# Two-layer transformer backbone: gated linear attention, latent attention, FFN, mixture of experts

A Trainium2 kernel in Tile, and a series of changes to it. Each change is traced through the code, then its result is given.

The kernel runs two layers over feature-major activations `xT`: gated linear attention and latent attention in each, then a dense feed-forward block in layer 0 and an eight-expert block in layer 1. Shift, scale and gate vectors for two conditioning vectors are kept in `modT[layer]`, 48 columns by 2, and are computed chunk by chunk (four columns each) by generators that are advanced between other work so that their weight loads overlap it. In `ffn` the 22 hidden tiles go in three parts, each with a gate and up loop followed by a down loop that adds into `xT` under the gate `g2`. Precise products use a high and a low float32r half and three TensorE matmuls into PSUM banks, while VectorE, ScalarE and GpSimd do the splits, norms and activations. Tiles come from tagged pools with a fixed number of slots, and tracked accesses in program order produce the semaphores.

## The inputs

The reference program's inputs, by name, type and shape:

~~~text
x: float32 [1, 256, 1024]
c: float32 [1, 1024]
ctx: float32 [1, 256, 1024]
c_ctx: float32 [1024]
w_mod: float32 [2, 1024, 6144]
b_mod: float32 [2, 6144]
ln1_g: float32 [2, 1024]
ln2_g: float32 [2, 1024]
w_in: float32 [2, 1024, 2016]
w_gla_g2: float32 [2, 2, 16, 256]
b_gla_g2: float32 [2, 2, 256]
gla_norm_g: float32 [2, 128]
mla_q_norm_g: float32 [2, 256]
w_uq: float32 [2, 256, 768]
mla_kv_norm_g: float32 [2, 128]
w_ukv: float32 [2, 128, 1024]
w_out: float32 [2, 1024, 1024]
ffn_w_gate: float32 [1, 1024, 2816]
ffn_w_up: float32 [1, 1024, 2816]
ffn_w_down: float32 [1, 2816, 1024]
router_w: float32 [1, 1024, 8]
exp_w_gate: float32 [1, 8, 1024, 3584]
exp_w_up: float32 [1, 8, 1024, 3584]
exp_w_down: float32 [1, 8, 3584, 1024]
final_norm_g: float32 [1024]
~~~

## The kernel

This version passes the check below. Parts that the changes do not touch are left out, as marked.

~~~python
from contextlib import ExitStack
import numpy as np
import concourse.bass as bass
import concourse.tile as tile
from concourse import mybir
from concourse._compat import with_exitstack
F32 = mybir.dt.float32
F32R = mybir.dt.float32r
U8 = mybir.dt.uint8
U32 = mybir.dt.uint32
I32 = mybir.dt.int32
AF = mybir.ActivationFunctionType
ALU = mybir.AluOpType
AX = mybir.AxisListType
PSUM = bass.MemoryType.PSUM
P = 128
KD = 8
EPS = 1e-6
BS = [64, 32, 16, 8, 4, 2, 1]
NLEV = len(BS)
SCALE = 192.0 ** -0.5
FT0 = 22
PARTS = [(0, 8), (8, 8), (16, 6)]
NE = 8
NCH = 7
LOGEXP = "natural_log_exp_and_others"
(C_O32, C_ID, C_BC, C_ONE, C_S32, C_M256, C_M128, C_PERM, C_DUP, C_DUPS, C_COS, C_SIN, C_END) = (
    0, 32, 160, 672, 800, 832, 864, 896, 1024, 1152, 1280, 1536, 1792)
M_TRI, M_IOTA, M_FOLD, M_SLOT, M_END = 0, 128, 488, 496, 500
NS, MORE = 96, 1
V_BM, V_LN1, V_LN2, V_FIN, V_GLA, V_QN, V_KVN, V_C, V_END = 0, 96, 112, 128, 136, 138, 142, 144, 160
G_TM, G_KM, G_MK, G_END = 0, 1920, 2176, 2560
Q_W, K_W, E_W = 64 * NLEV, 64 * (NLEV - 1), 960
@with_exitstack
def backbone(ctx: ExitStack, tc: tile.TileContext, io, out, dbg=None, upto="all"):
    nc = tc.nc
    dbg = dbg or {}
    def dump(name, ap):
        if name in dbg:
            nc.sync.dma_start(dbg[name], ap)
    def pool(stack, name, bufs=1, **kw):
        return stack.enter_context(tc.tile_pool(name=name, bufs=bufs, reuse_waits="tile", **kw))
# ... lines 43 to 47 left out
    def bank(name, tag="pj"):
        return ps.tile([P, 512], F32, tag=tag, name=name, bufs=2)
    def log_exp_set():
        tc.keep_in_program_order(nc.scalar.preload_act_table_set(LOGEXP))
    log_exp_set()
    vec = cst.tile([P, V_END], F32, name="vec")
    nc.sync.dma_start(vec, io["vecs"])
    cf = cst.tile([P, C_END], F32, name="cf")
    nc.sync.dma_start(cf[:, :C_ID], io["cst"][:, :C_ID])
    ident = cf[:, C_ID:C_ID + P]
    one = cst.tile([P, 1], F32, name="one")
    nc.vector.memset(one, 1.0)
    eps = cst.tile([P, 1], F32, name="eps")
    nc.vector.memset(eps, EPS)
    def x_tile(name):
        return xp.tile([P, KD, 512], F32, tag="x", name=name)
    modT = [cst.tile([P, 48, 2], F32, name=f"modT{i}") for i in range(2)]
    lnneg = cst.tile([P, 40], F32, name="lnneg")
    nc.vector.tensor_scalar(lnneg, vec[:, V_LN1:V_GLA], -0.5, None, op0=ALU.mult)
    gneg = cst.tile([P, 8], F32, name="gneg")
    nc.vector.tensor_scalar(gneg, vec[:, V_GLA:V_C], -0.5, None, op0=ALU.mult)
    cs = cst.tile([P, KD, 38], F32, name="cs")
    nc.gpsimd.memset(cs, 0.0)
    sg = cst.tile([P, 16], F32, name="sg")
    def log_sigmoid(o, x):
        nc.scalar.activation(o, x, AF.Abs)
        nc.scalar.activation(o, o, AF.Exp, scale=-1.0)
        nc.scalar.activation(o, o, AF.Ln, bias=one)
        nc.vector.scalar_tensor_tensor(o, x, 0.0, o, op0=ALU.min, op1=ALU.subtract)
    cvec = vec[:, V_C:V_END]
    log_sigmoid(sg, cvec)
    nc.scalar.activation(sg, sg, AF.Exp)
    nc.vector.tensor_mul(cs[:, :, 6:8], cvec.rearrange("p (v k) -> p k v", v=2), sg.rearrange("p (v k) -> p k v", v=2))
    def mm3(o, ah, al, bh, bl, first, last):
        nc.tensor.matmul(o, ah, bh, start=first, stop=False)
        nc.tensor.matmul(o, ah, bl, start=False, stop=False)
        pe_last[:] = [nc.tensor.matmul(o, al, bh, start=False, stop=last).ins]
    def split(src, hi, lo, eng=None):
        nc.scalar.activation(hi, src, AF.Copy)
        (eng or nc.vector).tensor_sub(lo, src, hi.bitcast(F32))
    def rstd_of(ms, n, tp, tag, preload=False):
        ln = tp.tile([P, n], F32, tag="n1", name=f"ln_{tag}", bufs=1)
        if preload:
            log_exp_set()
        ins = nc.scalar.activation(ln, ms, AF.Ln, bias=eps)
        if preload:
            tc.keep_in_program_order(ins)
        y = tp.tile([P, n], F32, tag="n2", name=f"y_{tag}", bufs=1)
        moe_in["exp"] = nc.scalar.activation(y, ln, AF.Exp, scale=-0.5).ins
        a = tp.tile([P, n], F32, tag="n1", name=f"a_{tag}", bufs=1)
        nc.vector.scalar_tensor_tensor(a, ms, EPS, y, op0=ALU.add, op1=ALU.mult)
        nc.vector.tensor_mul(a, a, y)
        r = tp.tile([P, n], F32, tag="n3", name=f"r_{tag}", bufs=1)
        nc.vector.scalar_tensor_tensor(r, a, -3.0, y, op0=ALU.add, op1=ALU.mult)
        return r
    def token_sums(sq, nt, n, col, tag):
        q = n // 4
        st_ = bank(f"st_{tag}", "t0")[:, :q]
        for k in range(nt):
            s = sq(k)
            for j in range(4):
                nc.tensor.matmul(st_[32 * j:32 * j + 32], cf[:, col:col + 32], s[:, q * j:q * j + q],
                                 start=k == 0, stop=k == nt - 1)
        return st_
    def token_rs(st_, tp, tag, preload=False):
        q = st_.shape[1]
        rq = rstd_of(st_, q, tp, tag, preload)
        bc = bank(f"ms_{tag}", "t0")[:, :4 * q]
        for j in range(4):
            nc.tensor.matmul(bc[:, q * j:q * j + q], cf[:, C_BC + P * j:C_BC + P * j + P], rq, start=True, stop=True)
        return bc
    def x_sums(xT, tag, sq):
        def square(k):
            s = sq(k)
            if k % 2:
                nc.scalar.activation(s, xT[:, k], AF.Square)
            else:
                nc.vector.tensor_mul(s, xT[:, k], xT[:, k])
            return s
        return token_sums(square, KD, 512, C_O32, tag)
    def x_rs(st_, r, tp, tag, preload=False):
        nc.scalar.activation(r, token_rs(st_, tp, tag, preload), AF.Copy)
        return r
    def scales(layer, which, later=False):
        a = cst.tile([P, 8, 2], F32, tag="A", name=f"A{layer}{which}", bufs=2)
# ... lines 133 to 135 left out
        def fill_in(h):
            nc.vector.scalar_tensor_tensor(a[:, h], m[:, o + 8 + h.start:o + 8 + h.stop, :], 1.0,
                                           ln[:, h, None].to_broadcast([P, 4, 2]), op0=ALU.add, op1=ALU.mult)
# ... lines 139 to 143 left out
    def hl_tiles(name):
        hi = [hm.tile([P, 4, 512], F32R, tag="hi", name=f"{name}hi{i}", bufs=2) for i in range(2)]
        lo = [hm.tile([P, 4, 512], F32R, tag="lo", name=f"{name}lo{i}", bufs=2) for i in range(2)]
        def at(tiles):
            get = lambda k: tiles[k // 4][:, k % 4]
            get.whole = tiles
            return get
        return at(hi), at(lo)
    def modulated(xT, n, rs, a, b, hi, lo, tp, tag, ks=range(KD)):
        for k in ks:
            f = tp.tile([P, 512], F32, tag="f", name=f"f_{tag}{k}", bufs=5)
            ws = [slice(256 * s, 256 * s + 256) for s in range(n // 256)]
            if k % 2:
                nc.gpsimd.tensor_mul(f[:, :n], xT[:, k, :n], rs)
                for s, w in enumerate(ws):
                    nc.scalar.activation(f[:, w], f[:, w], AF.Identity, bias=b[:, k, s:s + 1], scale=a[:, k, s:s + 1])
                split(f[:, :n], hi(k)[:, :n], lo(k)[:, :n])
                continue
            for s, w in enumerate(ws):
                nc.vector.scalar_tensor_tensor(f[:, w], xT[:, k, w], a[:, k, s:s + 1], rs[:, w],
                                               op0=ALU.mult, op1=ALU.mult)
                nc.scalar.activation(hi(k)[:, w], f[:, w], AF.Identity, bias=b[:, k, s:s + 1])
                nc.vector.scalar_tensor_tensor(lo(k)[:, w], f[:, w], b[:, k, s:s + 1], hi(k)[:, w].bitcast(F32),
                                               op0=ALU.add, op1=ALU.subtract)
    right = ExitStack()
    mraw, pe_last = [], []
    moe_in = {}
    pre = ExitStack()
    glc = pool(pre, "glc")
    stream = pool(pre, "stream")
    def raw_tile(shape, name):
        return stream.tile(shape, F32, tag="raw", name=name, bufs=2)
    def w_split(src, n, name, eng=None, shape=None):
        hi = stream.tile([P, KD, P], F32R, tag="whi", name=f"{name}h", bufs=2)[:, :n]
        lo = stream.tile([P, KD, P], F32R, tag="wlo", name=f"{name}l", bufs=2)[:, :n]
        if shape:
            hi, lo = (v.rearrange("p (j k) c -> p j k c", **shape) for v in (hi, lo))
        split(src, hi, lo, eng)
        return hi, lo
    def mod_turn(m, chunks):
        layer, c = chunks[0]
        pm = stream.tile([P, 512], F32, tag="pm", name=f"pm{layer}_{c}", bufs=1)
        nc.scalar.activation(pm, m, AF.Copy)
        for s in range(4):
            pe_last[:] = [nc.tensor.transpose(m[:, s * P:(s + 1) * P], pm[:, s * P:(s + 1) * P], ident).ins]
        n = 2 * len(chunks)
        red = stream.tile([P, 4, 8], F32, tag="red", name=f"red{layer}_{c}", bufs=1)[:, :, :n]
        nc.vector.tensor_reduce(red, m.rearrange("p (s j r) -> p s r j", s=4, j=4)[:, :, :n, :], axis=AX.X, op=ALU.add)
        for i, (layer, c) in enumerate(chunks):
            bm = vec[:, V_BM + 48 * layer + 4 * c:V_BM + 48 * layer + 4 * c + 4]
            nc.vector.tensor_add(modT[layer][:, 4 * c:4 * c + 4, :], red[:, :, 2 * i:2 * i + 2],
                                 bm[:, :, None].to_broadcast([P, 4, 2]))
    def mod_group(chunks, src=None, tag="pj"):
        m = bank(f"mod{chunks[0][0]}_{chunks[0][1]}", tag)
        big = src is not None
        for i, (layer, c) in enumerate(chunks):
            at = 6 - 2 * i
            for h in range(2 if big else 4):
                n = 4 if big else 2
                raw = (src or stream).tile([P, n, 512], F32, tag="rm", name=f"rm{layer}_{c}_{h}", bufs=None if big else 2)
                w = io["w_mod"][layer, c]
                if big:
                    nc.sync.dma_start(raw.rearrange("p (h j) f -> p h j f", h=2),
                                      w[2 * h:2 * h + 2].rearrange("h p j f -> p h j f"))
                else:
                    nc.sync.dma_start(raw, w[h])
                for j in range(n):
                    k = n * h + j
                    g = k % 4
                    ins = nc.tensor.matmul(m[32 * g:32 * g + 32, :], cs[:, k, at:at + 32], raw[:, j, :],
                                           start=i == 0 and k < 4, stop=i == len(chunks) - 1 and k >= 4)
            pe_last[:] = [ins.ins]
            yield
        mod_turn(m, chunks)
        yield
    def mod_chunks(layer, groups, src=None):
        for g in groups:
            yield from mod_group([(layer, c) for c in g], src)
    def drain(steps):
        for _ in steps:
            pass
    xT = x_tile("x0")
    for h in range(2):
        nc.sync.dma_start(xT[:, 4 * h:4 * h + 4], io["xT"][:, 4 * h:4 * h + 4])
    nc.sync.dma_start(cf[:, C_ID:C_ONE], io["cst"][:, C_ID:C_ONE])
    rs0 = glc.tile([P, 512], F32, tag="tmr", name="rs0", bufs=1)
    boot = ExitStack()
    start = boot.enter_context(tc.tile_pool(name="start", bufs=6, side=SIDE_R, reuse_waits="tile"))
    x_rs(x_sums(xT, "l0", lambda k: start.tile([P, 512], F32, tag="sq", name=f"sq0{k}", bufs=2)), rs0, start, "l0")
    drain(mod_group([(0, 0), (0, 2)], start, "t2"))
    w_first = []
    def load_first(i):
        w_first.append(raw_tile([P, 2, KD, P], f"rw0_{2 * i}"))
        nc.sync.dma_start(w_first[i], io["w_in"][0, i].rearrange("p (j k c) -> p j k c", j=2, c=P))
    load_first(0)
    tmr = glc.tile([P, 2, E_W], F32R, tag="tmr", name="tmr", bufs=1)
    kmr = glc.tile([P, 2, P], F32R, name="kmr")
    mask = glc.tile([P, 6, 64], U8, name="mask")
    def gla_constants(tp):
        raw = tp.tile([P, G_KM], F32, tag="gcr", name="gcr", bufs=1)
        nc.sync.dma_start(raw, io["gcst"][:, G_TM:G_KM])
        nc.gpsimd.tensor_copy(tmr.rearrange("p a b -> p (a b)"), raw)
        raw = tp.tile([P, G_KM], F32, tag="gcr", name="gcr2", bufs=1)[:, :G_END - G_KM]
        nc.sync.dma_start(raw, io["gcst"][:, G_KM:])
        nc.gpsimd.tensor_copy(kmr.rearrange("p a b -> p (a b)"), raw[:, :G_MK - G_KM])
        nc.gpsimd.tensor_copy(mask.rearrange("p a b -> p (a b)"), raw[:, G_MK - G_KM:])
    def layer_mix(layer, xT, x_src, fill, end, begun=None):
        ctx_on = layer == 0
        NQ = 512 if ctx_on else 256
        with ExitStack() as ll:
            tmp = pool(ll, f"tmp{layer}")
            short = ll.enter_context(ExitStack())
            act = pool(short, f"act{layer}")
            w2 = act.tile([P, 512], F32, tag="w2", name="w2", bufs=1)
            nc.sync.dma_start(w2[64:97], io["w2"][:, layer])
            kc = act.tile([P, 512], F32, tag="kc", name="kc", bufs=1)
            cq = act.tile([P, 2, 512], F32, name="cq")
            ckv = act.tile([P, 512], F32, name="ckv")
# ... lines 262 to 264 left out
            def proj_first():
                oo = [bank(f"pj0_{t}", ("pj", "t1")[t // 2]) for t in range(4)]
                def cut(p_, i):
                    hi, lo = w_split(w_first[p_][:, :, 4 * i:4 * i + 4], KD, f"w0_{p_}{i}", shape=dict(j=2))
                    return [(hi[:, j], lo[:, j]) for j in range(2)]
                def part(w, ts_, i, js):
                    for j in js:
                        k = 4 * i + j
                        for t in ts_:
                            hi, lo = w[t % 2 if len(w) == 2 else t]
                            mm3(oo[t], hi[:, j, :], lo[:, j, :], hhi(k), hlo(k), k == 0, k == KD - 1)
                def ordered(f, *args):
                    with tc.issue_after(pe_last[0]):
                        f(*args)
                second = mod_group([(0, 1), (0, 3)], start, "t2")
                w = cut(0, 0)
                mod_half(range(4))
# ... lines 282 to 296 left out
                def rest():
                    part(w, range(4), 1, range(4))
                    yield from oo
# ... lines 300 to 360 left out
            if layer == 0:
                nc.sync.dma_start(cf[:, C_ONE:], io["cst"][:, C_ONE:])
                with tc.tile_pool(name="gcr", bufs=1, reuse_waits="tile") as gcr:
# ... lines 364 to 370 left out
            with ExitStack() as gl:
                g1p = pool(gl, f"gla{layer}")
                *gates, cross = gla_states(layer, g1p, tmp, kq, vt, kc, w2)
                go = g1p.tile([P, 4, NQ], F32, name=f"go{layer}")
                def latents(i):
                    o = proj(9 + i if i else 5, NQ if i else 512)
                    if i:
                        nc.scalar.activation(cq[:, i - 1, :NQ], o, AF.Copy)
                    else:
                        nc.scalar.activation(ckv, o, AF.Copy)
                        norm_kv()
                    if i == 2:
                        norm_q()
                def sq_of(src, n, tag):
                    s = tmp.tile([P, n], F32, tag="sq", name=f"sq_{tag}", bufs=2)
                    nc.scalar.activation(s, src, AF.Square)
                    return s
                def norm_kv():
                    st_ = token_sums(lambda k: sq_of(ckv, 512, f"ck{layer}"), 1, 512, C_M128, f"ck{layer}")
                    r = token_rs(st_, tmp, f"ck{layer}")
                    nc.vector.scalar_tensor_tensor(ckv, ckv, gneg[:, 6 + layer:7 + layer], r, op0=ALU.mult, op1=ALU.mult)
                def norm_q():
                    st_ = token_sums(lambda k: sq_of(cq[:, k, :NQ], NQ, f"cq{layer}{k}"), 2, NQ, C_M256, f"cq{layer}")
                    r = token_rs(st_, tmp, f"cq{layer}")
                    for k in range(2):
                        g = gneg[:, 2 + 2 * layer + k:3 + 2 * layer + k]
                        nc.vector.scalar_tensor_tensor(cq[:, k, :NQ], cq[:, k, :NQ], g, r, op0=ALU.mult, op1=ALU.mult)
                def out_gate(h):
                    o = proj(12 + h, NQ)
                    s = tmp.tile([P, NQ], F32, tag="f", name=f"sr{layer}_{h}", bufs=2)
                    log_sigmoid(s, o)
                    nc.scalar.activation(s, s, AF.Exp)
                    nc.vector.tensor_mul(go[:, h, :], o, s)
# ... lines 404 to 428 left out
            for t in range(KD):
                w_t = io["w_out"][layer, t // 2]
                if t < 2:
                    raw = stream.tile([P, 1, KD, P], F32, tag="rm", name=f"ro{layer}_{t}", bufs=2)
                    nc.sync.dma_start(raw, w_t[:, t:t + 1])
                elif t % 2 == 0:
# ... lines 435 to 438 left out
                    elif t == 4:
                        raw = glc.tile([P, 2, KD, P], F32, tag="tmr", name=f"ro{layer}_{t}", bufs=1)
# ... lines 441 to 459 left out
    def mla_queries(layer, NQ, m1, tmp, act, kc, cq):
# ... lines 461 to 465 left out
        def rope(dst, sw, tag):
            t = tmp.tile([P, 512], F32, tag="f", name=f"rp{layer}{tag}", bufs=2)[:, :256]
            nc.vector.tensor_mul(t, sw, sinT)
            nc.vector.tensor_mul(dst, dst, cosT)
            nc.vector.tensor_add(dst, dst, t)
        def whole(name):
            return tmp.tile([P, 512], F32, tag="f", name=f"{name}{layer}", bufs=2)
# ... lines 473 to 493 left out
        def queries(h):
            qn = m1.tile([P, 512], F32, tag="eq", name=f"qn{h}", bufs=2)[:, :NQ]
# ... lines 496 to 499 left out
            qa = m1.tile([P, 2, 512], F32R, tag="kz", name=f"qa{h}", bufs=2)[:, :, :NQ]
# ... lines 501 to 505 left out
    def hi_lo(tp, hi_tag, lo_tag, n, name, lo_tp=None):
        return tuple(p_.tile([P, 512], F32R, tag=g, name=f"{name}_{g}", bufs=1)[:, :n]
                     for p_, g in ((tp, hi_tag), (lo_tp or tp, lo_tag)))
    def mla(layer, NQ, m1, tmp, ckv, mhi, mlo, kr, qr, queries, wukv):
# ... lines 510 to 519 left out
        for h in range(4):
# ... lines 521 to 524 left out
            u = tmp.tile([P, 512], F32, tag="sq", name=f"u{layer}_{h}", bufs=2)[:, :NQ]
            for grp in range(2 if ctx_on else 1):
                k0 = 0 if grp == 0 else 2
                nk = 4 - k0
                pth = m1.tile([P, 4, 256], F32R, tag="ek", name=f"pth{layer}_{h}{grp}", bufs=2)
                ptl = m1.tile([P, 4, 256], F32R, tag="qz", name=f"ptl{layer}_{h}{grp}", bufs=2)
                for qi in range(2):
# ... lines 532 to 537 left out
                    mx = tmp.tile([P, 4], F32, tag="mx", name=f"mx{layer}_{h}{q}", bufs=3)
                    nc.vector.reduce_max(mx[:, 0:1], s, axis=AX.X)
                    nc.vector.tensor_scalar(mx[:, 1:2], mx[:, 0:1], -SCALE, None, op0=ALU.mult)
                    pr = tmp.tile([P, 512], F32, tag="f", name=f"pr{layer}_{h}{q}", bufs=2)[:, :nk * P]
# ... lines 542 to 557 left out
    def gla_states(layer, g1, tmp, kq, vt, kc, w2):
        ctx_on = layer == 0
        ghi, glo = {}, {}
        for t in (2, 3, 0, 1):
            ghi[t] = g1.tile([P, 512], F32R, tag=f"gh{t}", name=f"ghi{t}", bufs=1)
            glo[t] = g1.tile([P, 512], F32R, tag=f"gl{t}", name=f"glo{t}", bufs=1)
        pst = g1.tile([P, 4, 2, 2, P], F32, name="pst")
        dps = bank(f"dps{layer}", "t2")
        for t in (2, 3, 0, 1):
# ... lines 567 to 569 left out
            a = tmp.tile([P, 512], F32, tag="sq", name=f"ga{layer}_{t}", bufs=2)
# ... lines 571 to 579 left out
            kt = tmp.tile([P, 512], F32, tag="f", name=f"kt{layer}_{t}", bufs=2)
# ... lines 581 to 595 left out
        dsum = tmp.tile([P, 512], F32, tag="sq", name=f"ds{layer}", bufs=2)
# ... lines 597 to 600 left out
        dec = g1.tile([P, 4, 4], F32, name="dec")
        nc.scalar.activation(dec, dtr.rearrange("p (c t r) -> p c t r", c=4, t=4)[:, :, :, 0], AF.Exp)
        S = {(3, 0): pst[:, 2, :, 0], (2, 1): pst[:, 3, :, 1]}
        for d, t, frm in ((0, 0, 3), (1, 1, 2), (0, 1, 0), (1, 0, 1)):
            src = S[frm, d]
            S[t, d] = dst = g1.tile([P, 2, P], F32, name=f"S{t}{d}")
# ... lines 607 to 609 left out
        cross = [g1.tile([P, P], F32, name=f"cross{hh}") for hh in range(2)]
# ... lines 611 to 613 left out
    def gla_tile(layer, t, g1, tmp, kq, vt, S, ghi, glo, cross):
        ts_ = slice(t * P, t * P + P)
        o = bank(f"o{layer}_{t}", "t2")
        ss = g1.tile([P, 4], F32, tag="ss", name=f"ss{layer}_{t}", bufs=2)
        for p_ in range(2):
            tag = f"{layer}_{t}{p_}"
            q, k = kq[:, 1, p_, ts_], kq[:, 0, p_, ts_]
            eq = g1.tile([P, 2, Q_W], F32, tag="eq", name=f"eq{tag}", bufs=2)
            ek = g1.tile([P, 2, 512], F32, tag="ek", name=f"ek{tag}", bufs=2)
            qz = g1.tile([P, 8, P], F32, tag="qz", name=f"qz{tag}", bufs=2)
            kz = g1.tile([P, 8, P], F32, tag="kz", name=f"kz{tag}", bufs=2)
            nc.gpsimd.tensor_scalar(qz[:, 7], q, 2.0, None, op0=ALU.mult)
            for d in range(2):
# ... lines 627 to 632 left out
                if (t, d) in S:
                    nc.gpsimd.tensor_mul(kz[:, 6 + d], q, ek[:, d, K_W:])
            for lv, b in enumerate(BS):
                for z, x, e in ((qz, q, eq), (kz, k, ek)):
                    if lv < 6 or z is qz:
                        v, x, e = (a_.rearrange(f, b=b, **kw) for a_, f, kw in (
                            (z[:, lv], "p (n s b) -> p n s b", dict(s=2)), (x, "p (n s b) -> p n s b", dict(s=2)),
                            (e[:, :, 64 * lv:64 * lv + 64], "p s (n b) -> p n s b", {})))
                        (nc.gpsimd if z is qz and lv == 6 else nc.vector).tensor_mul(v, x, e)
            for hh in range(2):
                h = 2 * p_ + hh
                r = slice(64 * hh, 64 * hh + 64)
                halves = [slice(64 * i, 64 * i + 64) for i in range(2)]
                w = bank(f"a{tag}{hh}", "t1").rearrange("p (l u) -> p l u", l=8)
                for slot, lv in enumerate((7, 0, 1, 2, 3, 4, 5, 6)):
                    ks = k if lv > 5 else kz[:, lv]
                    for i in range(2):
                        nc.tensor.matmul(w[halves[i], slot], ks[r, halves[i]], qz[r, lv, halves[1 - i if lv == 0 else i]],
                                         start=True, stop=True)
                at = g1.tile([P, 64], F32, tag="at", name=f"at{tag}{hh}", bufs=4)
                nc.scalar.activation(at, w[:, 0], AF.Copy)
                for i in range(2):
                    nc.scalar.activation(cross[hh][halves[i], halves[1 - i]], w[halves[i], 1], AF.Copy)
                for lv in range(1, NLEV):
                    nc.vector.copy_predicated(at, mask[:, lv - 1], w[:, lv + 1])
                oo = o[:, h * P:h * P + P]
                first = True
                for d in range(2):
                    if (t, d) in S:
# ... lines 662 to 664 left out
                for i in range(2):
                    nc.tensor.matmul(oo[halves[i]], at[halves[i]], vt[halves[i], t, h * P:h * P + P], start=False, stop=True)
                junk = tmp.tile([P, P], F32, tag="jk", name=f"jk{tag}{hh}", bufs=1)
                nc.scalar.activation(junk, oo, AF.Square, scale=128.0 ** -0.5, accum_out=ss[:, h:h + 1])
        rs = rstd_of(ss, 4, g1, f"o{layer}_{t}")
        on = tmp.tile([P, 512], F32, tag="sq", name=f"on{layer}_{t}", bufs=2)
        nc.vector.tensor_mul(on.rearrange("p (h v) -> p h v", h=4), o.rearrange("p (h v) -> p h v", h=4),
                             rs[:, :, None].to_broadcast([P, 4, P]))
        def done(go, mhi, mlo):
            tr = bank(f"tr{layer}_{t}", "t2")
            for h in range(4):
                nc.tensor.transpose(tr[:, h * P:h * P + P], on[:, h * P:h * P + P], ident)
            g = go[:, :, ts_]
            nc.vector.scalar_tensor_tensor(g, tr.rearrange("p (h t) -> p h t", h=4), gneg[:, layer:layer + 1], g,
                                           op0=ALU.mult, op1=ALU.mult)
            split(g, mhi.whole[0][:, :, ts_], mlo.whole[0][:, :, ts_], nc.gpsimd)
        return done
    def ffn(xT):
        with ExitStack() as ll:
            fm = ll.enter_context(tc.tile_pool(name="fm", bufs=4, reuse_waits="tile"))
            a2, sh2, g2 = scales(0, 1)
            hhi, hlo = hl_tiles("f")
            with ExitStack() as nl:
                md = pool(nl, "mdf", side=SIDE_R)
                st_ = x_sums(xT, "f", lambda k: md.tile([P, 512], F32, tag="sq", name=f"sqf{k}", bufs=8))
                rs = x_rs(st_, md.tile([P, 512], F32, name="rsf"), md, "f")
                modulated(xT, 512, rs, a2, sh2, hhi, hlo, md, "f")
            fp = pool(ll, "ffn")
            tmp = pool(ll, "ftmp")
            drain(mod_group([(0, 10), (0, 11), (1, 0), (1, 1)], fm))
            steps = mod_chunks(1, ((2, 3, 4, 5), (6, 7, 10, 11)), fm)
            for k0, nk in PARTS:
                ghi = fp.tile([P, KD, 512], F32R, tag="ghi", name=f"ghi{k0}")
                glo = fp.tile([P, KD, 512], F32R, tag="glo", name=f"glo{k0}")
                for t in range(nk):
                    raw = raw_tile([P, 2, KD, P], f"rg{k0 + t}")
                    nc.sync.dma_start(raw, io["w_gu"][k0 + t])
                    oo = []
                    for i in range(2):
                        hi, lo = w_split(raw[:, i], KD, f"g{k0 + t}{i}")
                        o = bank(f"gu{k0 + t}{i}", f"t{i}")
# ... lines 706 to 708 left out
                    s = tmp.tile([P, 512], F32, tag="f", name=f"sg{k0 + t}", bufs=2)
# ... lines 710 to 712 left out
                    next(steps, None)
                for t in range(KD):
                    if t % 2 == 0:
                        raw = raw_tile([P, 2, KD, P], f"rd{k0}_{t}")
                        nc.sync.dma_start(raw[:, :, :nk], io["w_d"][t // 2][:, :, k0:k0 + nk])
                    hi, lo = w_split(raw[:, t % 2, :nk], nk, f"d{k0}_{t}")
                    y = bank(f"yd{k0}_{t}", "t2")
                    for k in range(nk):
                        mm3(y, hi[:, k, :], lo[:, k, :], ghi[:, k, :], glo[:, k, :], k == 0, k == nk - 1)
                    for s in range(2):
                        w = slice(256 * s, 256 * s + 256)
                        nc.vector.scalar_tensor_tensor(xT[:, t, w], y[:, w], g2[:, t, s:s + 1], xT[:, t, w],
                                                       op0=ALU.mult, op1=ALU.add)
            sq = [hm.tile([P, 4, 512], F32, tag="lo", name=f"sq1{i}", bufs=2) for i in range(2)]
            log_exp_set()
            rs = x_rs(x_sums(xT, "l1", lambda k: sq[k // 4][:, k % 4]), glc.tile([P, 512], F32, name="rs1"), tmp, "l1")
            drain(mod_group([(1, 8), (1, 9)], fm, "t1"))
        dump("x1", xT)
        return rs
    def open_moe():
        a2, sh2, g2 = scales(1, 1)
        tok = pool(right, "tok", side=SIDE_R)
        raws = right.enter_context(ExitStack())
        mraw.extend((raws.enter_context(tc.tile_pool(name="mraw", bufs=8, side=SIDE_R, reuse_waits="tile")), raws))
        x = tok.tile([P, 2, 1024], F32, name="xtok")
        mc = tok.tile([P, M_END], F32, name="mc")
        nc.sync.dma_start(mc, io["mcst"])
        wr = tok.tile([P, KD, 32], F32, name="wr")
        nc.sync.dma_start(wr, io["w_r"])
        wsh = tok.tile([P, KD, NE], F32, name="wsh")
        nc.vector.tensor_mul(wsh, wr[:, :, :NE], sh2[:, :, 0:1].to_broadcast([P, KD, NE]))
        csum = tok.tile([P, NE], F32, name="csum")
        nc.vector.tensor_reduce(csum, wsh.rearrange("p k e -> p e k"), axis=AX.X, op=ALU.add)
        nc.vector.tensor_mul(wr, wr, a2[:, :, 0:1].to_broadcast([P, KD, 32]))
        lc = bank("lc", "t2")
        nc.tensor.matmul(lc[:, :NE], cf[:, C_ONE:C_ONE + P], csum, start=True, stop=True)
        lconst = tok.tile([P, NE], F32, name="lconst")
        nc.vector.tensor_copy(lconst, lc[:, :NE])
        lg = bank("lg", "t2")
        ss = tok.tile([P, 2, 5], F32, name="ss")
        moe_in.update(x=x, mc=mc, lg=lg, lconst=lconst, ss=ss, a2=a2, sh2=sh2, g2=g2)
        tb = {}
        def squares(part, src):
            junk = bank(f"junk{part}", "t2").rearrange("p (t c) -> p t c", t=2)
            for t in range(2):
                nc.scalar.activation(junk[:, t, :src.shape[2]], src[:, t], AF.Square, scale=1.0 / 32,
                                     accum_out=ss[:, t, part:part + 1])
        def each(xT, k):
            j = k % 4
            nc.tensor.matmul(lg[32 * j:32 * j + 32, :256], wr[:, k, :], xT[:, k, :256], start=k < 4, stop=k >= 4)
            solo = k >= 6
            kk = 0 if solo else k % 2
            if not kk:
                tb[0] = bank(f"tb{k}", f"t{(k if solo else k // 2) % 2}")
            o = tb[0].rearrange("p (t c) -> p t c", t=2)
            for t in range(2):
                nc.tensor.transpose(o[:, t, kk * P:kk * P + P], xT[:, k, t * P:t * P + P], ident)
            if solo or kk:
                k0 = k - kk
                w = slice(k0 * P, k * P + P)
                if solo:
                    squares(k - 3, o[:, :, :P])
                    nc.vector.tensor_copy(x[:, :, w], o[:, :, :P])
                else:
                    nc.scalar.activation(x[:, :, w], o, AF.Copy)
                    squares(k // 2, x[:, :, w])
        return each
    def moe(xT):
        mr = mraw[0]
        with ExitStack() as ll:
            mp = pool(ll, "moe")
            tmp = pool(ll, "mtmp")
            x, mc, lg, a2, sh2, g2 = (moe_in[n] for n in ("x", "mc", "lg", "a2", "sh2", "g2"))
            ss = moe_in["ss"]
            def token_rstd(i, s, tag, **kw):
                ms = tmp.tile([P, 2], F32, tag="ms", name=f"ms_{tag}", bufs=2)[:, :i]
                nc.vector.tensor_reduce(ms, s, axis=AX.X, op=ALU.add)
                return rstd_of(ms, i, tmp, tag, **kw)
            rs = token_rstd(2, ss, "m")
            rooted = moe_in["exp"]
            lgq = mp.tile([P, 256], F32, name="lgq")
# ... lines 794 to 797 left out
            lgs = mp.tile([P, 2, 8], F32, name="lgs")
# ... lines 799 to 802 left out
            tx = xp.tile([P, 2, 2, 1024], F32R, tag="x", name="tx")
# ... lines 804 to 806 left out
            mx = mp.tile([P, 2, 8], F32, name="mx")
            ix = mp.tile([P, 2, 8], U32, name="ix")
# ... lines 809 to 811 left out
            fx = mp.tile([P, 2, 2], F32, name="fx")
            nc.vector.tensor_copy(fx, ix[:, :, 0:2])
            oh = mp.tile([P, 2, 2, 8], F32, name="oh")
            nc.vector.tensor_tensor(oh, mc[:, None, None, M_IOTA:M_IOTA + 8].to_broadcast([P, 2, 2, 8]),
                                    fx[:, :, :, None].to_broadcast([P, 2, 2, 8]), op=ALU.is_equal)
            msel = mp.tile([P, 2, 8], F32, name="msel")
# ... lines 818 to 822 left out
            pos = mp.tile([P, 2, 8], F32, name="pos")
# ... lines 824 to 839 left out
            def load(src, name, home=None):
                if home is None:
                    home = free[rot[0] % len(free)]
                    rot[0] += 1
                tp, tag, bufs = home
                raw = tp.tile([P, 2048], F32, tag=tag, name=name, bufs=bufs)
                nc.sync.dma_start(raw, src)
                return raw
            def zeroed(shape, name, tp, dt=F32, **kw):
                z = tp.tile(shape, dt, name=name, **kw)
                (nc.vector if tp is ps else nc.gpsimd).memset(z.bitcast(F32), 0.0)
                return z
            G, U = (bank(n) for n in "GU")
            T, Tt = (bank(n, "t0") for n in ("T", "Tt"))
            Y, Y3 = (bank(n, "t1") for n in ("Y", "Y3"))
            back = zp.tile([P, 4, 256], F32R, name="back")
            yf = zeroed([P, 2, 512], "yf", zp)
            yhi, ylo = (zp.tile([P, 2, 512], F32R, name=n) for n in ("yhi", "ylo"))
            def select(e):
                sel = xsp.tile([P, 2, 2, NS], F32R, tag="sel", name=f"sel{e}", bufs=2)
                for i in range(2):
                    for t in range(2):
                        nc.vector.tensor_scalar(sel[:, t, i, :], iota, pos[:, t, e + i:e + i + 1], None, op0=ALU.is_equal)
                return sel
            def gather_pair(e, xs):
                sel = select(e)
                for k in range(KD):
                    o = bank(f"gx{e}_{k}", "t2")[:, :2 * NS]
                    for i, src in enumerate((thi, tlo)):
                        for t in range(2):
                            nc.tensor.matmul(o, src[:, t, k * P:k * P + P], sel[:, t].rearrange("p i s -> p (i s)"),
                                             start=i + t == 0, stop=i + t == 2)
                    nc.scalar.activation(xs[:, k].rearrange("p i s -> p (i s)"), o, AF.Identity, bias=sh2[:, k, 0:1],
                                         scale=a2[:, k, 0:1])
            def tokens_of(e):
                return xsp.tile([P, KD, 2, NS], F32, tag="xs", name=f"xs{e}", bufs=2)
            wts = mp.tile([P, 4, 2], F32, name="wts")
            comb = mp.tile([P, 2, 8], F32, name="comb")
            def weigh():
                nc.vector.tensor_sub(wts[:, 0], mx[:, :, 1], mx[:, :, 0])
                nc.scalar.activation(wts[:, 0], wts[:, 0], AF.Exp)
                nc.vector.tensor_scalar(wts[:, 1], wts[:, 0], 1.0, None, op0=ALU.add)
                nc.vector.reciprocal(wts[:, 2], wts[:, 1])
                nc.vector.tensor_mul(wts[:, 3], wts[:, 0], wts[:, 2])
                for t in range(2):
                    nc.vector.tensor_scalar(comb[:, t, :], oh[:, t, 0, :], wts[:, 2, t:t + 1], None, op0=ALU.mult)
                    nc.vector.scalar_tensor_tensor(comb[:, t, :], oh[:, t, 1, :], wts[:, 3, t:t + 1], comb[:, t, :],
                                                   op0=ALU.mult, op1=ALU.add)
            head = {}
            def weights_of(e, at, homes=(None, None)):
                return [head.pop((e, n, at), None) or load(io[n][e, at], f"{n}{e}_{at}", h)
                        for n, h in zip(("w_eg", "w_eu"), homes)]
            def early(e, at, homes=(None, None)):
                head.update({(e, n, at): r for n, r in zip(("w_eg", "w_eu"), weights_of(e, at, homes))})
# ... lines 894 to 902 left out
            cmax = mp.tile([P, 1], F32, name="cmax")
            nc.vector.reduce_max(cmax, count[:, :NE], axis=AX.X)
            cint = mp.tile([P, 1], I32, name="cint")
            nc.vector.tensor_copy(cint, cmax)
            over = mp.tile([P, NE], F32, name="over")
            nc.vector.tensor_scalar(over, count[:, :NE], 64.5, None, op0=ALU.is_gt)
            oint = mp.tile([P, NE], I32, name="oint")
            nc.vector.tensor_copy(oint, over)
            large = [nc.values_load(oint[0:1, e:e + 1], min_val=0, max_val=1) for e in range(NE)]
            where = zp.tile([P, NE, 256], F32, name="where")
            g2row, g2rest = (mp.tile([P, 512 // (1 + i)], F32, name=f"g2row{i}") for i in range(2))
            def lay_out():
# ... lines 915 to 920 left out
                for part, (n, dst) in enumerate(((2, g2row), (4, g2rest))):
                    o = bank(f"g2r{part}", "t2")
                    m = P // n
                    for k in range(KD):
                        dg = mp.tile([P, P], F32, tag="dg", name=f"dg{part}{k}", bufs=2)
# ... lines 926 to 930 left out
            def send_back(e):
                for q in range(4):
                    nc.vector.tensor_scalar(back[:, q], where[:, e], mc[:, M_SLOT + q:M_SLOT + q + 1], None,
                                            op0=ALU.is_equal)
# ... lines 935 to 957 left out
            def width(p):
                return 512 if p < 3 else 256
            def gate_up(e, p, xs, kt, raws, main, rest, step):
                i, N, nk = e % 2, width(p), 2 if p < 3 else 4
                raws = [r.rearrange("p (k h f) -> p k h f", k=nk, h=2) for r in raws]
# ... lines 963 to 978 left out
            def gated(e, p, big):
                N = width(p)
                s = mp.tile([P, 512], F32, tag="s", name=f"s{e}{p}{big}", bufs=2)[:, :N]
                tc.keep_in_program_order(nc.scalar.activation(s, G[:, :N], AF.Silu))
                nc.vector.tensor_mul(s, U[:, :N], s)
                s3 = None
                if big:
                    s3 = mp.tile([P, 512], F32, tag="s3", name=f"s3{e}{p}", bufs=2)[:, :N]
                    nc.scalar.activation(s3, T[:, :N], AF.Copy)
                return s, s3
            def turn(e, p, hid, big):
                N = width(p)
# ... lines 991 to 994 left out
                ht = mp.tile([P, 512], F32, tag="ht", name=f"ht{e}{p}{big}", bufs=2)[:, :N]
                nc.scalar.activation(ht, tr, AF.Copy)
                h3 = None
                if big:
# ... lines 999 to 1001 left out
                    h3 = mp.tile([P, 4, 2, 32], F32, tag="h3", name=f"h3{e}{p}", bufs=2)[:, :N // P]
                    sg3 = mp.tile([P, 4, 2, 32], F32, tag="sg3", name=f"sg3{e}{p}", bufs=1)[:, :N // P]
# ... lines 1004 to 1047 left out
            def soon(e):
                return tc.switch_hint({mybir.EngineType.PE: large[e]}, 2, f"size{e}")
# ... lines 1050 to 1085 left out
            lnrow = hm.tile([P, 1024], F32, tag="hi", name="lnrow", bufs=2)
# ... lines 1087 to 1092 left out
            fs = mp.tile([P, 2, 2], F32, name="fs")
            for n in range(2):
                for t in range(2):
                    junk = mp.tile([P, 512], F32, tag="sg", name=f"junk{n}{t}", bufs=2)
                    nc.scalar.activation(junk, x[:, t, 512 * n:512 * n + 512], AF.Square, scale=1.0 / 32,
                                         accum_out=fs[:, t, n:n + 1])
            res = hm.tile([P, 2, 1024], F32, tag="lo", name="res", bufs=2)
# ... lines 1100 to 1119 left out
    spill = dram.tile([P, KD, 256], F32, name="spill")
# ... lines 1121 to 1128 left out
def overflow(tc, nc, first, v):
# ... lines 1130 to 1133 left out
    with tc.tile_pool(name=f"ov{first}", bufs=1, reuse_waits="tile") as op, tc.For_i(0, NE, 1) as ev:
        pc = op.tile([P, 4], F32, name="pc")
# ... lines 1136 to 1138 left out
        sel = op.tile([P, 2, P], F32R, name="ovsel")
        sel_t = op.tile([P, 256], F32R, name="ovselT")
        w_slot = op.tile([P, 1], F32, name="ovw")
# ... lines 1142 to 1149 left out
        xhi = op.tile([P, KD, P], F32R, name="ovxhi")
        xlo = op.tile([P, KD, P], F32R, name="ovxlo")
        for k in range(KD):
# ... lines 1153 to 1156 left out
            f = op.tile([P, 512], F32, tag="sg", name=f"ovgf{k}", bufs=2)[:, :P]
# ... lines 1158 to 1160 left out
        def cut(src, name):
            hi = op.tile([P, 1024], F32R, tag="ehi", name=f"{name}h", bufs=2)
            lo = op.tile([P, 1024], F32R, tag="elo", name=f"{name}l", bufs=2)
            split(src, *(w.rearrange("p (k c) -> p k c", c=src.shape[2]) for w in (hi, lo)))
            return hi, lo
        def weights(n, at, width=None):
            src = io[n][bass.ds(ev, 1), at].rearrange("o p c -> p (o c)")
            if width is None:
                return src
            return src.rearrange("p (k h f) -> p k h f", k=2, h=2)[:, :, width]
        y = [bank(f"ovy{n}") for n in range(2)]
        for c in range(NCH):
            oo = []
            for i, n in enumerate(("w_eg", "w_eu")):
                o = bank(f"oveg{c}{i}", f"t{i}")
                for half in range(2):
                    raw = op.tile([P, 4, 512], F32, tag="raw", name=f"ovr{c}{i}{half}", bufs=3)
# ... lines 1178 to 1189 left out
            s = op.tile([P, 512], F32, tag="sg", name=f"ovs{c}", bufs=2)
# ... lines 1191 to 1195 left out
            hh = op.tile([P, 512], F32R, tag="hh", name=f"ovhh{c}", bufs=2)
            hl = op.tile([P, 512], F32R, tag="hl", name=f"ovhl{c}", bufs=2)
            split(tr, hh, hl)
            for half in range(2):
                raw = op.tile([P, 2, 1024], F32, tag="raw", name=f"ovd{c}{half}", bufs=3)
# ... lines 1201 to 1208 left out
        g2row = op.tile([P, 2, 512], F32, name="ovg2")
        for n in range(2):
            o = bank(f"ovg{n}", "t2")
            for q in range(4):
                dg = op.tile([P, P], F32, tag="dg", name=f"ovdg{n}{q}", bufs=2)
# ... lines 1214 to 1216 left out
        for n in range(2):
            f = op.tile([P, 512], F32, tag="sg", name=f"ovyf{n}", bufs=2)
            nc.vector.scalar_tensor_tensor(f, y[n], w_slot, g2row[:, n], op0=ALU.mult, op1=ALU.mult)
            yh = op.tile([P, 512], F32R, tag="hh", name=f"ovyh{n}", bufs=2)
            yl = op.tile([P, 512], F32R, tag="hl", name=f"ovyl{n}", bufs=2)
# ... lines 1222 to 1228 left out
SIDE_R = "right"
def constants():
# ... lines 1231 to 1276 left out
    return {"cst": c, "mcst": np.ascontiguousarray(m.astype(f)), "gcst": np.ascontiguousarray(g.astype(f))}
def layout(x, c, ctx, c_ctx, w_mod, b_mod, ln1_g, ln2_g, w_in, w_gla_g2, b_gla_g2, gla_norm_g,
           mla_q_norm_g, w_uq, mla_kv_norm_g, w_ukv, w_out, ffn_w_gate, ffn_w_up, ffn_w_down,
           router_w, exp_w_gate, exp_w_up, exp_w_down, final_norm_g):
# ... lines 1281 to 1320 left out
def build(arrays, dbg_shapes=None, upto="all"):
    import concourse.bacc as _bacc
    nc = _bacc.Bacc("TRN2", target_bir_lowering=False, num_devices=1)
    io = {n: nc.dram_tensor(f"in_{n}", v.shape, mybir.dt.from_np(v.dtype), kind="ExternalInput").ap()
          for n, v in arrays.items()}
    out = nc.dram_tensor("out_0", (P, 2, 1024), F32, kind="ExternalOutput").ap()
    dbg = {n: nc.dram_tensor(f"dbg_{n}", s, F32, kind="ExternalOutput").ap() for n, s in (dbg_shapes or {}).items()}
    with tile.TileContext(nc) as tc:
        backbone(tc, io, out, dbg, upto)
    return nc
def kernel(**inputs):
    from concourse.bass_utils import run_bass_kernel_spmd as _run
    arrays = layout(**{k: np.asarray(v) for k, v in inputs.items()})
    nc = build(arrays)
    r = _run(nc, [{f"in_{n}": v for n, v in arrays.items()}], core_ids=[0])
    o = r.results[0]["out_0"]
    return np.ascontiguousarray(o.transpose(1, 0, 2).reshape(1, 256, 1024))
~~~

## The check

Each version is built for the chip and then run in the instruction-level simulator with its race detector on. The run must end, and the outputs must be finite and agree with the reference within bounds. A version can fail by a data race (a PSUM bank conflict among them), a semaphore race, a deadlock, NaN or inf, wrong values, a read of memory that it has not written, or a refusal by the build. The simulator fills memory that was never written with NaN and refuses most reads of bytes that still belong to an earlier tile. Tile gives a tile its slot at its first write; tiles of one tag take their slots in the order in which the code first writes them, while other ready work may be reordered; a deadlock over slots is found when the kernel is built.

## Change 1, to the kernel above

This one passes the check and is taken as given; some later changes start from it.

~~~diff
--- before.py
+++ after.py
@@ -62,6 +62,7 @@
     def x_tile(name):
         return xp.tile([P, KD, 512], F32, tag="x", name=name)
     modT = [cst.tile([P, 48, 2], F32, name=f"modT{i}") for i in range(2)]
+    nc.gpsimd.memset(modT[1], 0.0)
     lnneg = cst.tile([P, 40], F32, name="lnneg")
     nc.vector.tensor_scalar(lnneg, vec[:, V_LN1:V_GLA], -0.5, None, op0=ALU.mult)
     gneg = cst.tile([P, 8], F32, name="gneg")
@@ -216,6 +217,40 @@
             yield
         mod_turn(m, chunks)
         yield
+    def mod_sums(groups, src, tp):
+        for items in groups:
+            sums = {}
+            for layer, c in dict.fromkeys(i[:2] for i in items):
+                vs = [v for l_, c_, v in items if (l_, c_) == (layer, c)]
+                for h in range(2):
+                    raw = src.tile([P, 4, 512], F32, tag="rm", name=f"rm{layer}_{c}_{h}", bufs=None)
+                    nc.sync.dma_start(raw.rearrange("p (h j) f -> p h j f", h=2),
+                                      io["w_mod"][layer, c, 2 * h:2 * h + 2].rearrange("h p j f -> p h j f"))
+                    for j in range(4):
+                        k = 4 * h + j
+                        for v in vs:
+                            by = cs[:, k, 6 + v:7 + v]
+                            if k == 0:
+                                sums[layer, c, v] = tp.tile([P, 512], F32, tag="msum", name=f"ms{layer}_{c}_{v}", bufs=4)
+                            o = sums[layer, c, v]
+                            if k == 0:
+                                nc.vector.tensor_scalar(o, raw[:, j, :], by, None, op0=ALU.mult)
+                            else:
+                                nc.vector.scalar_tensor_tensor(o, raw[:, j, :], by, o, op0=ALU.mult, op1=ALU.add)
+                        yield
+            layer, c, _ = items[0]
+            m = bank(f"mod{layer}_{c}")
+            for g, i in enumerate(items):
+                nc.tensor.matmul(m[32 * g:32 * g + 32, :], cf[:, C_ONE:C_ONE + 32], sums[i], start=True, stop=True)
+            pm = stream.tile([P, 512], F32, tag="pm", name=f"pm{layer}_{c}", bufs=1)
+            nc.scalar.activation(pm, m, AF.Copy)
+            for s in range(4):
+                nc.tensor.transpose(m[:, s * P:(s + 1) * P], pm[:, s * P:(s + 1) * P], ident)
+            turned = m.rearrange("p (s g r) -> p g s r", s=4, g=4)
+            for g, (layer, c, v) in enumerate(items):
+                b = V_BM + 48 * layer + 4 * c
+                nc.vector.tensor_add(modT[layer][:, 4 * c:4 * c + 4, v], turned[:, g, :, 0], vec[:, b:b + 4])
+            yield
     def mod_chunks(layer, groups, src=None):
         for g in groups:
             yield from mod_group([(layer, c) for c in g], src)
~~~

## Change 2, to the kernel above

~~~diff
--- before.py
+++ after.py
@@ -726,7 +726,7 @@
             sq = [hm.tile([P, 4, 512], F32, tag="lo", name=f"sq1{i}", bufs=2) for i in range(2)]
             log_exp_set()
             rs = x_rs(x_sums(xT, "l1", lambda k: sq[k // 4][:, k % 4]), glc.tile([P, 512], F32, name="rs1"), tmp, "l1")
-            drain(mod_group([(1, 8), (1, 9)], fm, "t1"))
+            drain(steps)
         dump("x1", xT)
         return rs
     def open_moe():
~~~

The change ends `ffn` by draining `steps` where it used to drain a `mod_group` over chunks 8 and 9 of layer 1. Two things are to be checked: whether every column of `modT[1]` that `scales(1, 1)` reads has been written by then, and whether what `steps` still holds at that point can issue correctly after the `x_rs` call.

`mod_turn` writes columns 4c to 4c + 3 for chunk c. In `ffn`, layer 1 gets chunks 0 and 1 from the first `mod_group`, and `steps` is built from `((2, 3, 4, 5), (6, 7, 10, 11))`. That makes ten chunks of twelve, and the columns left are 32 to 39. The 48 columns are two sets of shift, scale and gate, eight columns each, and `scales(1, 1)` takes the second set. `fill_in` reads the scale block, `m[:, o + 8 + h.start:o + 8 + h.stop, :]`, which is columns 32 to 39: exactly chunks 8 and 9.

A group of four chunks yields four times and once more after `mod_turn`, so two groups yield 10 times. The loops over `PARTS` hold 8 + 8 + 6 = 22 tiles with one `next(steps, None)` each, so `steps` is exhausted long before the `x_rs` call and `drain(steps)` issues nothing. Neither of its groups names chunk 8 or 9 in any case. `fill_in` therefore reads eight columns of `modT[1]` that nothing has written.

Verdict: it reads memory that it has not written, or goes out of bounds.

Result: the version read memory that it had not written, or went out of bounds.

~~~text
RuntimeError: Attempt to read data for sbuf tensor modT1_79 (id: 11) accessed memory that's uninitialized
~~~

## Change 3, on top of change 1

~~~diff
--- before.py
+++ after.py
@@ -62,7 +62,6 @@
     def x_tile(name):
         return xp.tile([P, KD, 512], F32, tag="x", name=name)
     modT = [cst.tile([P, 48, 2], F32, name=f"modT{i}") for i in range(2)]
-    nc.gpsimd.memset(modT[1], 0.0)
     lnneg = cst.tile([P, 40], F32, name="lnneg")
     nc.vector.tensor_scalar(lnneg, vec[:, V_LN1:V_GLA], -0.5, None, op0=ALU.mult)
     gneg = cst.tile([P, 8], F32, name="gneg")
@@ -726,8 +725,11 @@
                 modulated(xT, 512, rs, a2, sh2, hhi, hlo, md, "f")
             fp = pool(ll, "ffn")
             tmp = pool(ll, "ftmp")
-            drain(mod_group([(0, 10), (0, 11), (1, 0), (1, 1)], fm))
-            steps = mod_chunks(1, ((2, 3, 4, 5), (6, 7, 10, 11)), fm)
+            both = [[(layer, c + i, v) for i in range(2) for v in range(2)] for layer, c in ((0, 10), (1, 0), (1, 2))]
+            steps = mod_sums(both + [[(1, c + i, 0) for i in range(4)] for c in (4, 8)], fm, tmp)
+            def step(n):
+                for _ in range(n):
+                    next(steps, None)
             for k0, nk in PARTS:
                 ghi = fp.tile([P, KD, 512], F32R, tag="ghi", name=f"ghi{k0}")
                 glo = fp.tile([P, KD, 512], F32R, tag="glo", name=f"glo{k0}")
@@ -737,6 +739,7 @@
                     oo = []
                     for i in range(2):
                         hi, lo = w_split(raw[:, i], KD, f"g{k0 + t}{i}")
+                        step(2)
                         o = bank(f"gu{k0 + t}{i}", f"t{i}")
                         for k in range(KD):
                             mm3(o, hi[:, k, :], lo[:, k, :], hhi(k), hlo(k), k == 0, k == KD - 1)
~~~

The change drops the `modT[1]` zero-fill and has `mod_sums`, advanced in the gate and up loop, replace the drained four-chunk `mod_group` and the `mod_chunks` generator in `ffn`. Two things are to be checked: whether the `next` calls on `steps` suffice to write every chunk no other call writes, and whether each `modT[1]` column left without a second-vector value is never read.

In `mod_sums` a `yield` closes each pass of `j`, so a chunk takes 2 × 4 = 8 advances, and a group takes one more for its matmuls, transposes and `tensor_add` writes. The three groups of `both` need 3 × (16 + 1) = 51, and the two four-chunk groups need 2 × (32 + 1) = 66, 117 in all. Each gate and up tile advances `steps` by two calls of `step(2)` and the remaining `next(steps, None)`, five in total, and 22 tiles give 110. The last group, layer 1 chunks 8 to 11, writes `modT[1]` only in advance 117. It never gets there.

`drain(mod_group([(1, 8), (1, 9)], fm, "t1"))` supplies chunks 8 and 9 with both vectors, which covers what `fill_in` reads. Chunks 4 to 7 lack the second vector, and the printed reads of `sh2` take `0:1`. Chunks 10 and 11 lack even the first vector. They are columns 40 to 47, the gate that `open_moe` puts into `moe_in` as `g2` and that `moe` takes out to lay out `g2row` and `g2rest`. That read meets unwritten memory in `modT[1]`.

Verdict: it reads memory that it has not written, or goes out of bounds.

Result: the version read memory that it had not written, or went out of bounds.

~~~text
RuntimeError: Attempt to read data for sbuf tensor modT1_79 (id: 11) accessed memory that's uninitialized
~~~

## Change 4, on top of change 1

~~~diff
--- before.py
+++ after.py
@@ -726,8 +726,11 @@
                 modulated(xT, 512, rs, a2, sh2, hhi, hlo, md, "f")
             fp = pool(ll, "ffn")
             tmp = pool(ll, "ftmp")
-            drain(mod_group([(0, 10), (0, 11), (1, 0), (1, 1)], fm))
-            steps = mod_chunks(1, ((2, 3, 4, 5), (6, 7, 10, 11)), fm)
+            both = [[(layer, c + i, v) for i in range(2) for v in range(2)] for layer, c in ((0, 10), (1, 0), (1, 2))]
+            steps = mod_sums(both + [[(1, c + i, 0) for i in range(4)] for c in (4, 8)], fm, tmp)
+            def step(n):
+                for _ in range(n):
+                    next(steps, None)
             for k0, nk in PARTS:
                 ghi = fp.tile([P, KD, 512], F32R, tag="ghi", name=f"ghi{k0}")
                 glo = fp.tile([P, KD, 512], F32R, tag="glo", name=f"glo{k0}")
@@ -737,6 +740,7 @@
                     oo = []
                     for i in range(2):
                         hi, lo = w_split(raw[:, i], KD, f"g{k0 + t}{i}")
+                        step(2)
                         o = bank(f"gu{k0 + t}{i}", f"t{i}")
                         for k in range(KD):
                             mm3(o, hi[:, k, :], lo[:, k, :], hhi(k), hlo(k), k == 0, k == KD - 1)
@@ -745,12 +749,12 @@
                     nc.scalar.activation(s, oo[0], AF.Silu)
                     nc.vector.tensor_mul(s, oo[1], s)
                     split(s, ghi[:, t, :], glo[:, t, :])
-                    next(steps, None)
                 for t in range(KD):
                     if t % 2 == 0:
                         raw = raw_tile([P, 2, KD, P], f"rd{k0}_{t}")
                         nc.sync.dma_start(raw[:, :, :nk], io["w_d"][t // 2][:, :, k0:k0 + nk])
                     hi, lo = w_split(raw[:, t % 2, :nk], nk, f"d{k0}_{t}")
+                    step(2)
                     y = bank(f"yd{k0}_{t}", "t2")
                     for k in range(nk):
                         mm3(y, hi[:, k, :], lo[:, k, :], ghi[:, k, :], glo[:, k, :], k == 0, k == nk - 1)
@@ -761,7 +765,7 @@
             sq = [hm.tile([P, 4, 512], F32, tag="lo", name=f"sq1{i}", bufs=2) for i in range(2)]
             log_exp_set()
             rs = x_rs(x_sums(xT, "l1", lambda k: sq[k // 4][:, k % 4]), glc.tile([P, 512], F32, name="rs1"), tmp, "l1")
-            drain(mod_group([(1, 8), (1, 9)], fm, "t1"))
+            drain(steps)
         dump("x1", xT)
         return rs
     def open_moe():
~~~

The change computes the modulation chunks in `ffn` with `mod_sums`, advanced two steps per weight split in both loops and drained at the end. Two things are to be checked: whether chunks 10 and 11 of `modT[0]` are written before the down loop first reads `g2`, and whether the four `msum` buffers cover all sums alive at once.

`scales(0, 1)` hands out `g2` before `steps` exists, so `g2` is a view of `modT[0]` columns 40 to 47, chunks 10 and 11, the first group of `both`. Two chunks take 2 × 8 advances, and the matmuls, transposes and `tensor_add` writes run in advance 17. The first part makes 8 tiles × 2 splits × `step(2)` = 32 advances before its down loop. The writes are thus traced in the fifth tile, and each `scalar_tensor_tensor` with `g2[:, t, s:s + 1]` waits on them as a read after a write.

Every group has four items: two chunks by two vectors, or four chunks by one. Each sum is first written at `k == 0` and last read by `nc.tensor.matmul(..., sums[i], ...)`, so four are alive in four `msum` slots. For its slot the next group's first write waits for those matmuls, which need finished sums and a `pj` bank that earlier work frees, so no circle forms.

All groups take 117 advances and the loops make 88 + 48 = 136, so every sum is finished. The `memset` leaves defined zeros in the second vector of chunks 4 to 11 for `fill_in`. The printed uses of `a2` and `sh2` in layer 1 take `0:1`, and layer 1 outputs cover `NQ` = 256 tokens, one span of vector 0, so the values that those zeros replace are not needed.

Verdict: it passes the check.

Result: the version passed the check.

## Change 5, on top of change 4

~~~diff
--- before.py
+++ after.py
@@ -740,7 +740,6 @@
                     oo = []
                     for i in range(2):
                         hi, lo = w_split(raw[:, i], KD, f"g{k0 + t}{i}")
-                        step(2)
                         o = bank(f"gu{k0 + t}{i}", f"t{i}")
                         for k in range(KD):
                             mm3(o, hi[:, k, :], lo[:, k, :], hhi(k), hlo(k), k == 0, k == KD - 1)
@@ -749,6 +748,7 @@
                     nc.scalar.activation(s, oo[0], AF.Silu)
                     nc.vector.tensor_mul(s, oo[1], s)
                     split(s, ghi[:, t, :], glo[:, t, :])
+                    next(steps, None)
                 for t in range(KD):
                     if t % 2 == 0:
                         raw = raw_tile([P, 2, KD, P], f"rd{k0}_{t}")
~~~

The change replaces the two-step advances of `steps` in the gate and up loop by one `next` per tile, keeping those in the down loop. Two things are to be checked: whether `drain(steps)` finishes every remaining chunk before `modT[1]` is read, and whether `modT[0]` chunks 10 and 11 are written before the first down-loop update that reads `g2`.

The gate and up loop now makes 22 advances and the three down loops make 24 × 2 = 48, 70 of the 117 that `mod_sums` holds. `drain(steps)` iterates the remaining 47 before `ffn` returns, so layer 1 gets all its vector 0 columns, and the `memset` has filled the second vector. `modT[1]` is sound.

`modT[0]` chunks 10 and 11 are the first group of `both`. Two chunks take 16 advances for the sums, and the `tensor_add` into `modT[0]` runs in advance 17. The first part has `nk` = 8, so 8 advances are made when its down loop begins, and `step(2)` at t = 0 brings them to 10. The next statements are the matmuls into `y` and `nc.vector.scalar_tensor_tensor(xT[:, t, w], y[:, w], g2[:, t, s:s + 1], ...)`. `g2` is the gate view, so this reads column 40 of `modT[0]`.

Advance 17 comes only with the `step(2)` at t = 4. The reads for t = 0 to 3 are earlier in program order, so the tracked edge makes the write wait for the read, and the first down update takes memory that nothing has written.

Verdict: it reads memory that it has not written, or goes out of bounds.

Result: the version read memory that it had not written, or went out of bounds.

~~~text
RuntimeError: Attempt to read data for sbuf tensor modT0_78 (id: 10) accessed memory that's uninitialized
~~~
